# A change to a kernel

A Trainium2 kernel in raw Bass. Each change is traced through the code before it is run; then its result is given, and at the end why.

## The inputs

From the reference program:

~~~python
D_MODEL = 2048
BATCH = 1
SEQ = 256
DEPTH = 1
D_CONV = 512
N_CONV_GROUPS = 4
D_ATT = 1024
N_HEADS = 8
HEAD_DIM = 128
D_CFM = 512
N_CFM_GROUPS = 4
D_MIX = D_CONV + D_ATT + D_CFM
D_IN = 3 * D_CONV + 3 * D_ATT + 2 * D_CFM
SHORT_CONV_W = 3
CFM_CONV_W = 31
MOBA_BLOCK = 256
MOBA_TOPK = 3
Q_CHUNK = 64
N_GROUPS = 4
EXPERTS_PER_GROUP = 8
N_EXPERTS = N_GROUPS * EXPERTS_PER_GROUP
TOPK_IN_GROUP = 2
D_EXPERT = 512
ROW_BLOCK = 128
EPS = 1e-6
NEG = -1e30
kernel_name = 'hymba_parallel_conv_moba_conformer_hmoe'
_drawn_inputs = setup_inputs
def setup_inputs(seed: int = 0) -> dict:
    key = jax.random.key(seed)
    ks = jax.random.split(key, 20)
    L, D = DEPTH, D_MODEL
    def nrm(k, shape, scale):
        return jax.random.normal(k, shape, jnp.float32) * scale
    return {
        'x': nrm(ks[0], (BATCH, SEQ, D), 1.0),
        'norm1_g': 1.0 + nrm(ks[1], (L, D), 0.01),
        'w_in': nrm(ks[2], (L, D, D_IN), D ** -0.5),
        'conv_a_w': nrm(ks[3], (L, SHORT_CONV_W, D_CONV), SHORT_CONV_W ** -0.5),
        'conv_c_w': nrm(ks[4], (L, CFM_CONV_W, D_CFM), CFM_CONV_W ** -0.5),
        'conv_c_b': nrm(ks[5], (L, D_CFM), 0.01),
        'ln_c_g': 1.0 + nrm(ks[6], (L, D_CFM), 0.01),
        'ln_c_b': nrm(ks[7], (L, D_CFM), 0.01),
        'w_out': nrm(ks[8], (L, D_MIX, D), D_MIX ** -0.5),
        'norm2_g': 1.0 + nrm(ks[9], (L, D), 0.01),
        'router_g_w': nrm(ks[10], (L, D, N_GROUPS), D ** -0.5),
        'router_g_b': nrm(ks[11], (L, N_GROUPS), 0.01),
        'router_e_w': nrm(ks[12], (L, D, N_EXPERTS), D ** -0.5),
        'router_e_b': nrm(ks[13], (L, N_EXPERTS), 0.01),
        'w_gate': nrm(ks[14], (L, N_EXPERTS, D, D_EXPERT), D ** -0.5),
        'w_up': nrm(ks[15], (L, N_EXPERTS, D, D_EXPERT), D ** -0.5),
        'w_down': nrm(ks[16], (L, N_EXPERTS, D_EXPERT, D), D_EXPERT ** -0.5),
        'final_g': 1.0 + nrm(ks[17], (D,), 0.01),
    }
def setup_inputs(seed=0):
    import zlib
    import numpy as np
    out = dict(_drawn_inputs(seed))
    spreads = {}
    factors = {'norm1_g': 2.909,
     'conv_c_b': 3.441,
     'ln_c_g': 14.004,
     'ln_c_b': 49.054,
     'norm2_g': 3.218,
     'router_g_b': 8.883,
     'router_e_b': 19.693,
     'final_g': 180.779}
    for name, (base, spread) in spreads.items():
        noise = np.random.default_rng([zlib.crc32(name.encode()), seed]).standard_normal(out[name].shape)
        drawn = base * np.exp(spread * noise) if base else spread * noise
        out[name] = __import__('jax').numpy.asarray(drawn.astype(out[name].dtype))
    for name, factor in factors.items():
        out[name] = (out[name] * factor).astype(out[name].dtype)
    return out
~~~

## The kernel

This version passes the check below. Parts that the changes do not touch are left out, as marked.

~~~python
from contextlib import ExitStack
import concourse.bass as bass
from concourse import mybir
ALU = mybir.AluOpType
ACT = mybir.ActivationFunctionType
AX = mybir.AxisListType
F32 = mybir.dt.float32
F32R = mybir.dt.float32r
I32 = mybir.dt.int32
U32 = mybir.dt.uint32
P = 128
S = 256
T = S // P
D = 2048
C = D // P
NB = 512
J = NB // P
# ... lines 18 to 21 left out
E = GROUPS * PER_GROUP
SLOTS = 2 * S
W_ROWS = 64
OVER = SLOTS // W_ROWS - 1
HD = D // 2
# ... lines 27 to 29 left out
CW = C * NB // STAGES
MASKED = -3.0e33
COL_BG, COL_CG, COL_XV, COL_Q, COL_K, COL_V, COL_A, COL_GATE = 0, 512, 1024, 1536, 2560, 3584, 4608, 5120
FIRST_BLOCKS = [COL_A, COL_GATE, COL_CG, COL_XV, COL_BG]
N_FIRST = len(FIRST_BLOCKS)
# ... lines 35 to 48 stand in the diff
        def sem(name):
            return ctx.enter_context(nc.semaphore(name))
        x_tok = sb("x_tok", [P, T, D])
# ... lines 52 to 56 left out
        pick = sb("pick", [P, T, SLOTS], F32R)
        chosen = sb("chosen", [P, 3, T, E])
        starts = sb("starts", [P, E + OVER + 1])
        counts = sb("counts", [P, E + OVER])
# ... lines 61 to 67 left out
        ring = [sb(f"ring{k}", [P, PIECE]) for k in range(PIECES)]
        spare = sb("spare", [P, 2 * CW])
        ZC = S + TAPS_A - 1
# ... lines 71 to 78 left out
        zone_u = sb("zone_u", [P, max(Z0 + J * ZC, (C + 1) * SLOTS)])
        def u3(at, a_, b_, pat="p (a b) -> p a b"):
# ... lines 81 to 83 left out
        h_tok_c = zone_u[:, 0:T * D].rearrange("p (t k c) -> p t c k", t=T, c=C)
        h2T = u3(T * D, C, S)
        par = zone_u[0:N_PAR, T * D:T * D + NB]
        rg = zone_u[:, T * D + NB:T * D + NB + C * GROUPS]
        re = zone_u[:, T * D + 2 * NB:T * D + 2 * NB + C * E]
        qT, kT = u3(Q0, HALF_HEADS, S), u3(K0, HALF_HEADS, S)
        v_tok = u3(V0, T, NB)
        cvT, tmpT = u3(CV0, J, S), u3(TMP0, J, S)
        sqT = u3(TMP0, J, S)
        hcT, zT = u3(HC0, J, HCW), u3(Z0, J, ZC)
        logits = u3(TMP0, HALF_HEADS, SOFT)
        x_sorted = u3(0, C, SLOTS)
# ... lines 96 to 101 stand in the diff
        before = sb("before", [P, P])
        g1 = sb("g1", [P, C])
        g2 = sb("g2", [P, C])
        rbias = sb("rbias", [GROUPS + E, 1])
        small = sb("small", [P, 72])
        lg = sb("lg", [P, T, GROUPS + E])
        r4 = sb("r4", [P, 4, T, GROUPS])
        r8 = sb("r8", [P, 6, T, PER_GROUP])
        sq_parts = r8[:, 5, :, 0:D // NB]
# ... lines 111 to 127 stand in the diff
        silu_g = sb("silu_g", [P, NB])
        hidden = sb("hidden", [W_ROWS, NB])
        final_w = sb("final_w", [P, D])
# ... lines 131 to 133 left out
        bank = [ctx.enter_context(nc.psum_tensor(f"bank{i}", [P, NB], F32)) for i in range(8)]
# ... lines 135 to 139 left out
        lo_made = sem("lo_made")
        used = sem("used")
        consts = sem("consts")
# ... lines 143 to 175 left out
        y_act = sem("y_act")
# ... lines 177 to 204 left out
        tables_ready = sem("tables_ready")
        piece_loaded = [sem(f"piece_loaded{k}") for k in range(PIECES)]
        in_used = sem("in_used")
        down_used = sem("down_used")
        win_ready = sem("win_ready")
        silu_done = sem("silu_done")
        hidden_ready = sem("hidden_ready")
        turn_started = sem("turn_started")
# ... lines 213 to 227 stand in the diff
        def col(i, n=1):
            return small[:, i:i + n]
        SS, MS, RT_, RSTD = col(0, 2), col(2, 2), col(4, 2), col(6, 2)
        NMAX, ESUM, ERCP, MAX = (small[:, 8 * i:8 * i + 8] for i in range(1, 5))
        GM, GS, GR, PGRP, KM4 = (col(20 + 2 * i, 2) for i in range(5))
        EM, ES, ER, Q1, Q2, KM8 = (col(30 + 2 * i, 2) for i in range(6))
# ... lines 234 to 243 stand in the diff
        def chunk(n):
            return n + 1
        def columns(w, c0):
            return [w[:, m * CM:(m + 1) * CM, bass.ds(c0, NB)] for m in range(STAGES)]
# ... lines 248 to 255 stand in the diff
                    sp.wait_ge(lo_made, chunk(4 * b + (m - 4)))
                dst = stage[m][:, :]
                if len(src.shape) == 3:
                    dst = dst.rearrange("p (c n) -> p c n", c=CM)
                sp.dma_start(dst, src).then_inc(w_loaded[m], 16)
        def split_hi(act, b, br, m):
            act.wait_ge(w_loaded[m], b * 16 + 16)
            if not (isinstance(b, int) and 4 * b + m < PARTS):
                act.wait_ge(used, chunk(4 * b + (m - PARTS)))
            nc.scalar.activation(w_hi[(br + m) % PARTS][:, :], stage[m][:, :], ACT.Copy).then_inc(hi_made, 1)
        def split_lo(dve, b, br, m):
            i = (br + m) % PARTS
            dve.wait_ge(hi_made, chunk(4 * b + m))
            nc.vector.tensor_tensor(w_lo[i][:, :], stage[m][:, :], w_hi[i][:, :].bitcast(F32),
# ... lines 270 to 278 stand in the diff
            for t in range(T):
                sp.dma_start(x_tok[:, t, :], a["x"][0, t * P:(t + 1) * P, :]).then_inc(x_loaded[t], 16)
            for row, src in ((R_WA, a["conv_a_w"][0]), (R_WC, a["conv_c_w"][0]), (R_CB, a["conv_c_b"]),
                             (R_LG, a["ln_c_g"]), (R_LB, a["ln_c_b"])):
                sp.dma_start(par[row:row + src.shape[0], :], src).then_inc(par_loaded, 16)
            sp.dma_start(g1[:, :], a["norm1_g"][0].rearrange("(p c) -> p c", c=C)).then_inc(par_loaded, 16)
            for n, c0 in enumerate(FIRST_BLOCKS):
                load(sp, n, columns(w_in, c0))
                if n == 0:
                    sp.dma_start(g2[:, :], a["norm2_g"][0].rearrange("(p c) -> p c", c=C)).then_inc(router_loaded, 16)
                    sp.dma_start(rg[:, :], a["router_g_w"][0].rearrange("(p c) g -> p (c g)", c=C)).then_inc(router_loaded, 16)
                    sp.dma_start(re[:, :], a["router_e_w"][0].rearrange("(p c) g -> p (c g)", c=C)).then_inc(router_loaded, 16)
                    sp.dma_start(rbias[0:GROUPS, :], a["router_g_b"].rearrange("o g -> g o")).then_inc(router_loaded, 16)
                    sp.dma_start(rbias[GROUPS:, :], a["router_e_b"].rearrange("o g -> g o")).then_inc(router_loaded, 16)
            with sp.Fori(0, N_HALVES) as f:
                for m, c0 in enumerate((COL_Q, COL_K, COL_V)):
# ... lines 295 to 332 stand in the diff
                with sp.Fori(E, E + OVER) as t:
                    e = sp.value_load(over_i[0:1, bass.ds(t - E, 1)], min_val=0, max_val=E - 1)
                    load_expert(t, e)
            for t in range(T):
                for i, half in enumerate(FINAL_HALVES):
                    sp.wait_ge(fin_ready, 2 * t + i + 1)
                    sp.dma_start(out[t * P:(t + 1) * P, half], x_tok[:, t, half]).then_inc(stored, 16)
            sp.wait_ge(stored, 16 * 2 * T)
        @block.gpsimd
        def _(pool):
            step = [0]
            def link(ins):
# ... lines 345 to 351 stand in the diff
            pool.affine_select(out=ident[:, :], in_=ident[:, :], compare_op=ALU.not_equal, fill=1.0,
                               base=0, pattern=[[-1, P]], channel_multiplier=1).then_inc(consts, 1)
            pool.iota(bias_d[:, 0:P], pattern=[[1, P]], base=0, channel_multiplier=-1,
                      allow_small_or_imprecise_dtypes=True)
            link(pool.iota(bias_d[:, P:3 * P], pattern=[[1, 2 * P]], base=-P, channel_multiplier=-1,
                           allow_small_or_imprecise_dtypes=True))
            pool.affine_select(out=bias_d[:, 0:P], in_=bias_d[:, 0:P], compare_op=ALU.is_ge, fill=MASKED,
                               base=0, pattern=[[-1, P]], channel_multiplier=1).then_inc(consts, 1)
            pool.affine_select(out=bias_d[:, P:3 * P], in_=bias_d[:, P:3 * P], compare_op=ALU.is_ge, fill=MASKED,
                               base=P, pattern=[[-1, 2 * P]], channel_multiplier=1).then_inc(consts, 1)
            link(pool.memset(before[:, :], 1.0))
            pool.affine_select(out=before[:, :], in_=before[:, :], compare_op=ALU.is_ge, fill=0.0,
# ... lines 364 to 371 stand in the diff
            pool.tensor_copy(rw[:, :, 0:GROUPS], rg.rearrange("p (c g) -> p c g", c=C)).then_inc(rw_ready, 1)
            pool.tensor_copy(rw[:, :, GROUPS:], re.rearrange("p (c g) -> p c g", c=C)).then_inc(rw_ready, 1)
            pool.wait_ge(rw_ready, 2)
# ... lines 375 to 405 stand in the diff
            def link(ins):
                step[0] += 1
                ins.then_inc(act_step, 1)
                act.wait_ge(act_step, step[0])
# ... lines 410 to 412 left out
            for t in range(T):
                act.wait_ge(x_loaded[t], 16)
                nc.scalar.activation(h_tok[:, t, :], x_tok[:, t, :], ACT.Square, accum_out=SS[:, t:t + 1]).then_inc(sum_sq, 1)
# ... lines 416 to 434 left out
            def a_out():
                act.wait_ge(pads, 2)
                act.wait_ge(used, chunk(3))
                for j in range(J):
                    nc.scalar.activation(hcT[:, j, TAPS_C - 1:HCW], bank[j][:, 0:S], ACT.Copy).then_inc(proj_act, 1)
            def gate_out():
                act.wait_ge(used, chunk(7))
                for j in range(J):
                    nc.scalar.activation(tmpT[:, j, :], bank[4 + j][:, 0:S], ACT.Sigmoid).then_inc(proj_act, 1)
            def cg_out():
                act.wait_ge(used, chunk(11))
                for j in range(J):
                    nc.scalar.activation(zT[:, j, TAPS_A - 1:ZC], bank[j][:, 0:S], ACT.Copy).then_inc(proj_act, 1)
# ... lines 448 to 451 left out
            for j in range(J):
                act.wait_ge(y_f32, j + 1)
                nc.scalar.activation(yT_hi[:, j, :], tmpT[:, j, :], ACT.Copy).then_inc(y_hi_made, 1)
            with act.Fori(0, N_HALVES) as f:
# ... lines 456 to 460 left out
                act.wait_ge(used, chunk(4 * b0 + 3))
                for j in range(J):
                    nc.scalar.activation(qT[:, j, :], bank[4 + j][:, 0:S], ACT.Copy, scale=float(P) ** -0.5).then_inc(proj_act, 1)
# ... lines 464 to 472 left out
                for h in range(HALF_HEADS):
                    act.wait_ge(neg_max, g + (h + 1))
                    for lo, hi, i in ((0, P, 2 * h), (P, 3 * P, 2 * h + 1)):
                        nc.scalar.activation(logits[:, h, lo:hi], logits[:, h, lo:hi], ACT.Exp, bias=NMAX[:, i:i + 1],
                                             accum_out=ESUM[:, i:i + 1]).then_inc(exps, 1)
                split_hi(act, b0 + 3, nb, 0)
                split_hi(act, b0 + 3, nb, 1)
                act.wait_ge(used, chunk(4 * b0 + 11))
                for t in range(T):
                    nc.scalar.activation(v_tok[:, t, :], bank[4 + t][:, :], ACT.Copy).then_inc(proj_act, 1)
                for h in range(HALF_HEADS):
                    act.wait_ge(probs_turned, g + (h + 1))
                    nc.scalar.activation(logits[:, h, :], bank[TURN_BANK[h]][:, 0:SOFT], ACT.Copy).then_inc(probsT_ready, 1)
                for h in range(HALF_HEADS):
                    act.wait_ge(att_out, g + (h + 1))
                    nc.scalar.activation(yT_hi[:, bass.ds(g + (J + h), 1), :].rearrange("p a s -> p (a s)"),
                                         bank[OUT_BANK[h]][:, 0:S], ACT.Copy).then_inc(y_hi_made, 1)
                split_hi(act, b0 + 3, nb, 2)
            for j in range(J):
                act.wait_ge(ln_centred, j + 1)
                nc.scalar.activation(sqT[:, j, :], cvT[:, j, :], ACT.Square).then_inc(ln_square, 1)
# ... lines 494 to 500 left out
            for j in range(J):
                act.wait_ge(ln_out, j + 1)
                nc.scalar.activation(yT_hi[:, 3 * J + j, :], cvT[:, j, :], ACT.Copy).then_inc(y_hi_made, 1)
            nc.scalar.activation(warm[:, :], warm[:, :], ACT.Sqrt)
            def squares(b):
                for t in range(T):
                    act.wait_ge(mixed_added, 2 * b + t + 1)
                    nc.scalar.activation(zone_u[:, (2 * b + t) * NB:(2 * b + t + 1) * NB], x_tok[:, t, b * NB:(b + 1) * NB],
                                         ACT.Square, accum_out=sq_parts[:, t, b:b + 1]).then_inc(sq_made, 1)
# ... lines 510 to 521 left out
            for t in range(T):
                act.wait_ge(h_ready, T + t + 1)
                act.wait_ge(used, chunk(4 * MOE_BLOCK0 - 1))
                nc.scalar.activation(h2_hi[:, t, :], h_tok[:, t, :], ACT.Copy).then_inc(h2_hi_made, 1)
# ... lines 526 to 530 left out
            nc.scalar.activation(cntT, bank[5][0:E, 0:P], ACT.Copy).then_inc(cnt_copied, 1)
            for c in range(1, C, 2):
                act.wait_ge(sorted_done, c + 1)
                nc.scalar.activation(x_sorted[:, c, :], bank[c % 4][:, :], ACT.Copy,
                                     scale=g2[:, c:c + 1]).then_inc(sorted_act, 1)
# ... lines 536 to 579 stand in the diff
            def link(ins):
                step[0] += 1
                ins.then_inc(dve_step, 1)
                dve.wait_ge(dve_step, step[0])
            V = nc.vector
            def rstd_of(n):
                dve.wait_ge(sum_sq, 2 * n)
                V.tensor_scalar(MS, SS, 1.0 / D, EPS, ALU.mult, ALU.add).then_inc(mean_sq, 1)
                dve.wait_ge(root, n)
                link(V.reciprocal(RSTD, RT_))
            dve.sem_inc(att_copied, HALF_HEADS)
            rstd_of(1)
            for t in range(T):
                V.tensor_scalar(h_tok[:, t, :], x_tok[:, t, :], RSTD[:, t:t + 1], None, ALU.mult).then_inc(h_ready, 1)
# ... lines 594 to 609 left out
            def gated(m):
# ... lines 611 to 617 left out
                for j in range(J):
                    V.tensor_scalar(cvT[:, j, :], hcT[:, j, 0:S], parT[:, j, R_WC:R_WC + 1],
                                    parT[:, j, R_CB:R_CB + 1], ALU.mult, ALU.add).then_inc(conv_tap, 1)
            def taps(first, last):
                with dve.Fori(first, last) as i:
                    for j in range(J):
                        dve.wait_ge(conv_tap, i * J + (j + 1 - J))
                        V.scalar_tensor_tensor(cvT[:, j, :], hcT[:, j, bass.ds(i, S)], parT[:, j, bass.ds(i + R_WC, 1)],
                                               cvT[:, j, :], ALU.mult, ALU.add).then_inc(conv_tap, 1)
# ... lines 627 to 631 left out
            def xv_out(m):
                if m == 1:
                    dve.wait_ge(used, chunk(4 * 3 + 3))
# ... lines 635 to 662 left out
            with dve.Fori(0, N_HALVES) as f:
# ... lines 664 to 701 left out
                for h in range(HALF_HEADS):
                    dve.wait_ge(y_hi_made, g + (J + h + 1))
                    at = bass.ds(g + (J + h), 1)
# ... lines 705 to 725 left out
            def add_mixed(b):
                dve.wait_ge(used, chunk(4 * (OUT_BLOCK0 + b) + 3))
                for t in range(T):
                    at = x_tok[:, t, b * NB:(b + 1) * NB]
# ... lines 730 to 745 left out
            V.tensor_scalar(logitsT, bank[5][0:GROUPS + E, 0:S], rbias[:, 0:1], None, ALU.add).then_inc(lt_copied, 1)
# ... lines 747 to 752 left out
            V.tensor_tensor(r4[:, 0], lgrp, spread(GM, GROUPS), ALU.subtract).then_inc(rt_in, 1)
# ... lines 754 to 770 left out
            V.tensor_tensor(r8[:, 0], r8[:, 2], spread(EM, PER_GROUP), ALU.subtract).then_inc(rt_in, 1)
# ... lines 772 to 791 left out
            V.tensor_tensor(chosen[:, 2], chosen[:, 0], chosen[:, 1], ALU.add).then_inc(chosen_ready, 1)
            for t in range(T):
                dve.wait_ge(h2_hi_made, t + 1)
                V.tensor_tensor(h2_lo[:, t, :], h_tok[:, t, :], h2_hi[:, t, :].bitcast(F32),
                                ALU.subtract).then_inc(h2_lo_made, 1)
            dve.wait_ge(pos_done, 1)
            posv = bank[4][:, 128:128 + T * E].rearrange("p (t e) -> p t e", t=T)
            for k in range(2):
                link(V.tensor_tensor(r32[:, k], chosen[:, k], posv, ALU.mult))
                link(V.tensor_reduce(SLOT[:, k * T:(k + 1) * T], r32[:, k], AX.X, ALU.add))
            dve.wait_ge(consts, CONSTS + 1)
            for t in range(T):
# ... lines 804 to 825 stand in the diff
                link(V.tensor_copy(start, starts[:, 0:E]))
                for i in range(OVER):
                    link(V.scalar_tensor_tensor(mask, left, float(W_ROWS), ramp[:, :], ALU.is_gt, ALU.mult))
                    link(V.tensor_reduce(KOV[:, i:i + 1], mask, AX.X, ALU.max))
                    link(V.tensor_scalar(mask, ramp[:, :], KOV[:, i:i + 1], None, ALU.is_equal))
                    V.scalar_tensor_tensor(start, mask, float(W_ROWS), start, ALU.mult, ALU.add)
                    link(V.scalar_tensor_tensor(left, mask, -float(W_ROWS), left, ALU.mult, ALU.add))
                    link(V.tensor_tensor(now, mask, start, ALU.mult))
# ... lines 834 to 876 stand in the diff
                                           ALU.mult, ALU.mult).then_inc(fin_ready, 1)
        @block.tensor
        def _(pe):
            M = nc.tensor
# ... lines 881 to 896 left out
            pe.wait_ge(consts, FIRST_CONSTS)
# ... lines 898 to 903 left out
            def parts(b, br, m):
                pe.wait_ge(lo_made, chunk(4 * b + m))
# ... lines 906 to 911 left out
            def channels(b, br, banks, before_chunk=None):
                for m in range(STAGES):
# ... lines 914 to 916 left out
                    for j in range(J):
                        for i in range(CM):
                            c, at = m * CM + i, slice(i * NB + j * P, i * NB + (j + 1) * P)
# ... lines 920 to 922 left out
            def rows(b, br, banks, left_hi, left_lo, before_chunk=None):
                for m in range(STAGES):
# ... lines 925 to 927 left out
                    for i in range(CM):
                        c, at = m * CM + i, slice(i * NB, (i + 1) * NB)
# ... lines 930 to 941 left out
            with pe.Fori(0, N_HALVES) as f:
# ... lines 943 to 965 left out
                for h in range(HALF_HEADS):
# ... lines 967 to 970 left out
                    M.matmul(dst[:, P:S], v_tok[:, 1, hd], logits[:, h, 2 * P:SOFT], start=False, stop=True).then_inc(att_out, 1)
# ... lines 972 to 990 left out
            pe.wait_ge(mixed_added, 2 * (D // NB))
# ... lines 992 to 1005 left out
            pe.wait_ge(consts, CONSTS)
# ... lines 1007 to 1016 left out
            M.matmul(bank[4][:, 192:192 + E], cntT, before[0:E, 0:E], start=True, stop=True)
            for t in range(T):
                ins = M.matmul(bank[4][:, 224:224 + E], ones[:, :], chosen[:, 2, t, :], start=(t == 0), stop=(t == T - 1))
# ... lines 1020 to 1022 left out
            for c in range(C):
                if c >= 4:
                    pe.wait_ge(sorted_act if c % 2 else sorted_dve, (c - 4) // 2 + 1)
                for t in range(T):
                    M.matmul(bank[c % 4][:, :], h2_hi_c[:, t, c, :], pick[:, t, :], start=(t == 0), stop=False)
                    ins = M.matmul(bank[c % 4][:, :], h2_lo_c[:, t, c, :], pick[:, t, :], start=False, stop=(t == T - 1))
# ... lines 1029 to 1072 stand in the diff
    import numpy as np
    import concourse.bacc as bacc
    from concourse.bass_utils import run_bass_kernel_spmd
    nc = bacc.Bacc("TRN2", target_bir_lowering=False, num_devices=1)
    arrays, aps = {}, {}
    for name in _INS:
        arr = np.ascontiguousarray(inputs[name])
# ... lines 1080 to 1086 stand in the diff
~~~

## The check

Each version is built for the chip and then run in the instruction-level simulator with its race detector on. The run must end, and the outputs must be finite and agree with the reference within bounds. A version can fail by a data race, a semaphore race, a deadlock, NaN or inf, wrong values, a read of memory that it has not written, or a refusal by the build. The simulator fills memory that was never written with NaN and refuses most reads of bytes that still belong to an earlier tile.

## Change 1, to the kernel above

~~~diff
--- before.py
+++ after.py
@@ -35,14 +35,16 @@
 N_HALVES = N_HEADS // HALF_HEADS
 OUT_BLOCK0 = N_FIRST + 3 * N_HALVES
 MOE_BLOCK0 = OUT_BLOCK0 + D // NB
-PIECES = 6
-PIECE = C * NB // 2
+QUARTERS = 4
+PIECES = 2 * QUARTERS + J
+PIECE = C * NB // QUARTERS
+RETURNS = 2 * (D // NB)
 assert MOE_BLOCK0 % 3 == 0 and PARTS == 3 and C % STAGES == 0
 R_WA, R_WC = 0, TAPS_A
 R_CB = R_WC + TAPS_C
 R_LG, R_LB = R_CB + 1, R_CB + 2
 N_PAR = R_LB + 1
-def hybrid_moe_program(nc, a, out, y_sorted):
+def hybrid_moe_program(nc, a, out):
     with ExitStack() as ctx:
         def sb(name, shape, dt=F32):
             return ctx.enter_context(nc.sbuf_tensor(name, shape, dt))
@@ -96,6 +98,9 @@
         x_sorted_pad = zone_u[:, C * SLOTS:C * SLOTS + P]
         win = spare[:, 0:C * W_ROWS].rearrange("p (c n) -> p c n", c=C)
         hiddenT = spare[:, C * W_ROWS:C * W_ROWS + J * W_ROWS]
+        GA0 = C * W_ROWS + J * W_ROWS
+        gates_now = spare[:, GA0:GA0 + T * P].rearrange("p (t r) -> p t r", t=T)
+        gatesT = spare[:, GA0 + T * P:GA0 + 2 * T * P]
         ident = sb("ident", [P, P])
         warm = sb("warm", [1, 1])
         ones = sb("ones", [P, P])
@@ -111,17 +116,15 @@
         r32 = sb("r32", [P, 4, T, E])
         logitsT = zone_u[0:GROUPS + E, C * SLOTS + 2 * P:C * SLOTS + 2 * P + S]
         cntT = zone_u[0:E, C * SLOTS + P:C * SLOTS + 2 * P]
-        row_of = sb("row_of", [P, E + OVER])
+        rank = sb("rank", [P, T, E + OVER])
+        gate_of = sb("gate_of", [P, T, E + OVER])
+        pos = sb("pos", [P, T, E])
+        sq_final = sb("sq_final", [P, T, D // NB])
         ramp = sb("ramp", [P, E])
         iota_row = sb("iota_row", [P, SLOTS])
-        iota_p = sb("iota_p", [P, 1])
+        iota_win = sb("iota_win", [P, 2 * W_ROWS])
         start_i = sb("start_i", [1, E + OVER + 1], I32)
-        count_i = sb("count_i", [1, E + OVER], I32)
         over_i = sb("over_i", [1, 2 * OVER], I32)
-        row_i = sb("row_i", [P, E + OVER], I32)
-        row_now = sb("row_now", [P, 1], I32)
-        row_p = sb("row_p", [P, 3])
-        slot_i = sb("slot_i", [P, 2 * T], I32)
         with ExitStack() as mixers:
             y_hi, y_lo = (mixers.enter_context(nc.sbuf_tensor(n, [P, C * S], F32R)) for n in ("y_hi", "y_lo"))
         y_rows = sb("y_rows", [P, HD])
@@ -213,15 +216,14 @@
         hidden_turned = sem("hidden_turned")
         hiddenT_ready = sem("hiddenT_ready")
         y_dve = sem("y_dve")
-        row_ready = sem("row_ready")
-        y_stored = sem("y_stored")
-        store_started = sem("store_started")
-        rows_free = sem("rows_free")
         fg_loaded = sem("fg_loaded")
-        slot_ready = sem("slot_ready")
-        gathered = [[sem(f"gathered{k}_{t}") for t in range(T)] for k in range(2)]
+        gates_made = sem("gates_made")
+        gates_turned = sem("gates_turned")
+        gatesT_ready = sem("gatesT_ready")
+        scattered = sem("scattered")
+        returned = sem("returned")
+        fin_squared = sem("fin_squared")
         fin_ms = sem("fin_ms")
-        fin_added = sem("fin_added")
         fin_root = sem("fin_root")
         fin_ready = sem("fin_ready")
         stored = sem("stored")
@@ -234,10 +236,9 @@
         GATE1, GATE2, TOP = col(42, 2), col(44, 2), col(46, 2)
         SLOT = small[:, 48:52]
         KOV, NONE = small[:, 52:52 + OVER], small[:, 52 + OVER:52 + 2 * OVER]
-        ROW_Q, ROW_H, ROW_2 = (row_p[:, i:i + 1] for i in range(3))
         UPPER = slice(W_ROWS, 2 * W_ROWS)
         FINAL_HALVES = (slice(0, D // 2), slice(D // 2, D))
-        FIRST_CONSTS, CONSTS = 2, 7
+        FIRST_CONSTS, CONSTS = 2, 6
         w_in = a["w_in"][0].rearrange("(p c) n -> p c n", c=C)
         w_out = a["w_out"][0].rearrange("(c p) n -> p c n", p=P)
         CM = C // STAGES
@@ -248,8 +249,8 @@
         def expert_pieces(e):
             gate, up, down = (a[n][0][bass.ds(e, 1)].rearrange("e (p x) n -> p (e x n)", p=P)
                               for n in ("w_gate", "w_up", "w_down"))
-            first, second = slice(0, PIECE), slice(PIECE, 2 * PIECE)
-            return [gate[:, first], up[:, first], gate[:, second], up[:, second], down[:, first], down[:, second]]
+            quarter = [slice(q * PIECE, (q + 1) * PIECE) for q in range(QUARTERS)]
+            return [w[:, at] for at in quarter for w in (gate, up)] + [down[:, at] for at in quarter]
         def load(sp, b, chunks):
             for m, src in enumerate(chunks):
                 if not (isinstance(b, int) and b == 0):
@@ -270,9 +271,8 @@
                                     ALU.subtract).then_inc(lo_made, 1)
         def x_sorted_from(first):
             return zone_u[:, bass.ds(first, C * SLOTS)].rearrange("p (c n) -> p c n", c=C)[:, :, 0:W_ROWS]
-        def gathered_rows(k, t):
-            return ring[k][:, t * D:(t + 1) * D]
         SCORE_BANK, TURN_BANK, OUT_BANK = (6, 7, 0, 1), (2, 3, 6, 7), (4, 5, 0, 1)
+        BACK_BANK, LAST_BANK, BACK_ORDER = (1, 3, 6, 7), (0, 2, 4, 5), (0, 2, 1, 3)
         block = ctx.enter_context(nc.Block())
         @block.sync
         def _(sp):
@@ -295,38 +295,31 @@
                     load(sp, f * 3 + (N_FIRST + m), columns(w_in, f * NB + c0))
             def load_piece(k, src):
                 sp.dma_start(ring[k][:, :], src).then_inc(piece_loaded[k], 16)
-            def load_even_pieces(t, e):
-                pieces = expert_pieces(e)
-                sp.wait_ge(in_used, 2 * t - 1)
-                load_piece(0, pieces[0])
-                sp.wait_ge(in_used, 2 * t)
-                load_piece(2, pieces[2])
-                sp.wait_ge(down_used, 2 * t - 1)
-                load_piece(4, pieces[4])
             first_pieces = expert_pieces(0)
             for b in range(D // NB):
                 load(sp, OUT_BLOCK0 + b, columns(w_out, b * NB))
                 if b == 1:
                     sp.wait_ge(used, chunk(4 * OUT_BLOCK0 - 1))
-                    load_piece(0, first_pieces[0])
-                    load_piece(1, first_pieces[1])
-            sp.wait_ge(lo_made, chunk(4 * MOE_BLOCK0 - 1))
-            load_piece(2, first_pieces[2])
-            load_piece(3, first_pieces[3])
+                    for k in range(4):
+                        load_piece(k, first_pieces[k])
+            for k in range(4, 8):
+                sp.wait_ge(lo_made, chunk(4 * (MOE_BLOCK0 - 1) + k - 4))
+                load_piece(k, first_pieces[k])
             sp.wait_ge(used, chunk(4 * MOE_BLOCK0 - 1))
-            load_piece(4, first_pieces[4])
-            load_piece(5, first_pieces[5])
+            for k in range(8, PIECES):
+                load_piece(k, first_pieces[k])
             sp.wait_ge(sorted_done, C)
             sp.dma_start(final_w[:, :], a["final_g"].rearrange("(o d) -> o d", o=1).broadcast_to([P, D])).then_inc(fg_loaded, 16)
             def load_expert(t, e):
                 for k, src in enumerate(expert_pieces(e)):
-                    if k in (0, 2):
-                        sp.wait_ge(in_used, 2 * t + (k // 2 - 1))
-                    if k >= 4:
-                        sp.wait_ge(down_used, 2 * t + (k - 5))
+                    if k < 2 * QUARTERS:
+                        if k % 2 == 0:
+                            sp.wait_ge(in_used, QUARTERS * t + (k // 2 + 1 - QUARTERS))
+                    else:
+                        sp.wait_ge(down_used, J * t + (k - 2 * QUARTERS + 1 - J))
                     load_piece(k, src)
             with sp.Fori(1, E) as e:
-                load_even_pieces(e, e)
+                load_expert(e, e)
             sp.wait_ge(tables_ready, 1)
             flag = sp.value_load(over_i[0:1, OVER:OVER + 1], min_val=0, max_val=E)
             with sp.If(flag > 0):
@@ -345,7 +338,6 @@
                 step[0] += 1
                 ins.then_inc(pool_step, 1)
                 pool.wait_ge(pool_step, step[0])
-            pool.sem_inc(rows_free, 1)
             pool.memset(warm[:, :], 1.0).then_inc(warm_set, 1)
             pool.memset(ones[:, :], 1.0).then_inc(consts, 1)
             link(pool.memset(ident[:, :], 0.0))
@@ -364,8 +356,8 @@
                                base=-1, pattern=[[1, P]], channel_multiplier=-1).then_inc(consts, 1)
             pool.iota(ramp[:, :], pattern=[[-1, E]], base=E, channel_multiplier=0,
                       allow_small_or_imprecise_dtypes=True).then_inc(consts, 1)
-            pool.iota(iota_p[:, :], pattern=[[1, 1]], base=0, channel_multiplier=1,
-                      allow_small_or_imprecise_dtypes=True).then_inc(consts, 1)
+            pool.iota(iota_win[:, :], pattern=[[0, 2], [1, W_ROWS]], base=0, channel_multiplier=0,
+                      allow_small_or_imprecise_dtypes=True)
             pool.iota(iota_row[:, :], pattern=[[1, SLOTS]], base=0, channel_multiplier=0,
                       allow_small_or_imprecise_dtypes=True).then_inc(consts, 1)
             pool.wait_ge(router_loaded, 16 * 5)
@@ -375,31 +367,6 @@
             pool.wait_ge(turned, C // 2)
             pool.memset(zT[:, :, 0:TAPS_A - 1], 0.0).then_inc(pads, 1)
             pool.memset(hcT[:, :, 0:TAPS_C - 1], 0.0).then_inc(pads, 1)
-            halves = y_sorted.rearrange("s (h d) -> (s h) d", h=2)
-            def store_rows(t):
-                pool.wait_ge(y_act, t + 2)
-                pool.wait_ge(y_dve, t + 2)
-                pool.wait_ge(row_ready, t + 1)
-                pool.sem_inc(store_started, 1)
-                pool.indirect_dma_start(
-                    out=halves, out_offset=bass.IndirectOffsetOnAxis(ap=row_now[:, 0:1], axis=0),
-                    in_=y_rows[:, :], in_offset=None, bounds_check=2 * SLOTS - 1,
-                    oob_is_err=False).then_inc(y_stored, 16)
-                pool.wait_ge(y_stored, 16 * t + 16)
-                pool.sem_inc(rows_free, 1)
-            with pool.Fori(0, E) as e:
-                store_rows(e)
-            pool.wait_ge(tables_ready, 1)
-            flag = pool.value_load(over_i[0:1, OVER:OVER + 1], min_val=0, max_val=E)
-            with pool.If(flag > 0):
-                with pool.Fori(E, E + OVER) as t:
-                    store_rows(t)
-            for t in range(T):
-                for k in range(2):
-                    pool.indirect_dma_start(
-                        out=gathered_rows(k, t), out_offset=None, in_=y_sorted,
-                        in_offset=bass.IndirectOffsetOnAxis(ap=slot_i[:, k * T + t:k * T + t + 1], axis=0),
-                        bounds_check=SLOTS - 1, oob_is_err=True).then_inc(gathered[k][t], 16)
         @block.scalar
         def _(act):
             step = [0]
@@ -536,44 +503,47 @@
             def window(t):
                 first = act.value_load(start_i[0:1, bass.ds(t, 1)], min_val=0, max_val=SLOTS)
                 nc.scalar.activation(win, x_sorted_from(first), ACT.Copy).then_inc(win_ready, 1)
-            def load_odd(k, t):
-                act.dma_start(ring[k][:, :], expert_pieces(t)[k]).then_inc(piece_loaded[k], 16)
-            def expert_act(t, loads_next):
-                if loads_next:
-                    act.wait_ge(in_used, 2 * t + 1)
-                    load_odd(1, t + 1)
-                act.wait_ge(in_used, 2 * t + 2)
-                if loads_next:
-                    load_odd(3, t + 1)
+            def expert_act(t):
+                act.wait_ge(in_used, QUARTERS * t + QUARTERS)
                 nc.scalar.activation(silu_g[UPPER, :], bank[0][0:W_ROWS, :], ACT.Silu).then_inc(silu_done, 1)
                 window(t + 1)
-                act.wait_ge(down_used, 2 * t + 2)
-                if loads_next:
-                    load_odd(5, t + 1)
-                act.wait_ge(rows_free, t + 1)
+                act.wait_ge(gates_turned, t + 1)
+                nc.scalar.activation(gatesT, bank[4][:, 0:T * P], ACT.Copy).then_inc(gatesT_ready, 1)
+                act.wait_ge(down_used, J * t + J)
+                if not (isinstance(t, int) and t == 0):
+                    act.wait_ge(scattered, RETURNS * t)
                 nc.scalar.activation(y_rows[:, 0:NB], bank[4][:, :], ACT.Copy).then_inc(y_act, 1)
-            act.sem_inc(y_act, 1)
             act.wait_ge(starts_ready, 1)
             act.wait_ge(sorted_act, C // 2)
             act.wait_ge(sorted_dve, C // 2)
             window(0)
-            expert_act(0, True)
+            expert_act(0)
             act.wait_ge(tables_ready, 1)
-            with act.Fori(1, E - 1) as e:
-                expert_act(e, True)
-            expert_act(E - 1, False)
+            flag = act.value_load(over_i[0:1, OVER:OVER + 1], min_val=0, max_val=E)
+            with act.Fori(1, E) as e:
+                expert_act(e)
             nc.scalar.activation(warm[:, :], warm[:, :], ACT.Sqrt)
-            flag = act.value_load(over_i[0:1, OVER:OVER + 1], min_val=0, max_val=E)
             with act.If(flag > 0):
                 with act.Fori(E, E + OVER) as t:
-                    expert_act(t, False)
+                    expert_act(t)
                 nc.scalar.activation(warm[:, :], warm[:, :], ACT.Sqrt)
-            for t in range(T):
-                act.wait_ge(fin_added, t + 1)
-                nc.scalar.activation(zone_u[:, t * D:(t + 1) * D], x_tok[:, t, :], ACT.Square,
-                                     accum_out=SS[:, t:t + 1]).then_inc(fin_root, 1)
+                act.wait_ge(returned, RETURNS * (E + OVER) + RETURNS // 2)
+            def final_squares(t, i):
+                n = BACK_ORDER[i]
+                act.wait_ge(returned, RETURNS * (E - 1) + RETURNS // 2 + t * (D // NB) + i + 1)
+                nc.scalar.activation(zone_u[:, (4 * t + n) * NB:(4 * t + n + 1) * NB], x_tok[:, t, n * NB:(n + 1) * NB],
+                                     ACT.Square, accum_out=sq_final[:, t, n:n + 1]).then_inc(fin_squared, 1)
+            def final_root(t):
                 act.wait_ge(fin_ms, t + 1)
                 nc.scalar.activation(RT_[:, t:t + 1], MS[:, t:t + 1], ACT.Sqrt).then_inc(fin_root, 1)
+            for n in range(D // NB):
+                final_squares(0, n)
+            final_squares(1, 0)
+            final_squares(1, 1)
+            final_root(0)
+            final_squares(1, 2)
+            final_squares(1, 3)
+            final_root(1)
         @block.vector
         def _(dve):
             step = [0]
@@ -804,22 +774,21 @@
                 link(V.tensor_scalar(pick[:, t, :], iota_row[:, :], SLOT[:, t:t + 1], None, ALU.is_equal))
                 V.scalar_tensor_tensor(pick[:, t, :], iota_row[:, :], SLOT[:, T + t:T + t + 1], pick[:, t, :].bitcast(F32), ALU.is_equal,
                                        ALU.add).then_inc(pick_ready, 1)
-            link(V.tensor_copy(slot_i[:, :], SLOT))
             link(V.memset(starts[:, E + OVER:], 0.0))
             link(V.tensor_copy(starts[:, 0:E], bank[4][:, 192:192 + E]))
             link(V.tensor_copy(counts[:, 0:E], bank[4][:, 224:224 + E]))
             V.memset(x_sorted_pad, 0.0)
             V.tensor_copy(start_i[:, 0:E], starts[0:1, 0:E]).then_inc(starts_ready, 1)
-            link(V.tensor_scalar(ROW_H, iota_p[:, 0:1], float(W_ROWS), None, ALU.is_ge))
-            link(V.scalar_tensor_tensor(ROW_Q, ROW_H, -float(W_ROWS), iota_p[:, 0:1], ALU.mult, ALU.add))
-            link(V.scalar_tensor_tensor(ROW_2, ROW_Q, 2.0, ROW_H, ALU.mult, ALU.add))
+            V.tensor_copy(pos[:, :, :], posv)
+            for t in range(T):
+                V.tensor_tensor(rank[:, t, 0:E], posv[:, t, :], starts[:, 0:E], ALU.subtract)
+                link(V.tensor_scalar(gate_of[:, t, 0:E], chosen[:, 0, t, :], GATE1[:, t:t + 1], None, ALU.mult))
+            for t in range(T):
+                V.scalar_tensor_tensor(gate_of[:, t, 0:E], chosen[:, 1, t, :], GATE2[:, t:t + 1], gate_of[:, t, 0:E],
+                                       ALU.mult, ALU.add)
             for c in range(0, C, 2):
                 dve.wait_ge(sorted_done, c + 1)
                 V.tensor_scalar(x_sorted[:, c, :], bank[c % 4][:, :], g2[:, c:c + 1], None, ALU.mult).then_inc(sorted_dve, 1)
-            def row_table(at):
-                link(V.tensor_scalar(row_of[:, at], counts[:, at], ROW_Q, float(8 * SLOTS), ALU.is_le, ALU.mult))
-                link(V.scalar_tensor_tensor(row_of[:, at], starts[:, at], 2.0, row_of[:, at], ALU.mult, ALU.add))
-                link(V.tensor_scalar(row_i[:, at], row_of[:, at], ROW_2, None, ALU.add))
             def crowded_tables():
                 left, start, mask, now = (over[:, i, :] for i in range(4))
                 V.tensor_copy(left, counts[:, 0:E])
@@ -834,43 +803,71 @@
                     link(V.tensor_reduce(starts[:, E + i:E + i + 1], now, AX.X, ALU.add))
                     link(V.tensor_tensor(now, mask, left, ALU.mult))
                     link(V.tensor_reduce(counts[:, E + i:E + i + 1], now, AX.X, ALU.add))
-                row_table(slice(E, E + OVER))
                 V.tensor_copy(start_i[:, E:], starts[0:1, E:])
                 link(V.tensor_scalar(NONE, KOV, -1.0, float(E), ALU.mult, ALU.add))
                 link(V.tensor_scalar(NONE, NONE, float(E - 1), None, ALU.min))
                 link(V.tensor_copy(over_i[:, 0:OVER], NONE[0:1, :]))
                 link(V.tensor_copy(over_i[:, OVER:2 * OVER], KOV[0:1, :]))
                 V.engine_nop().then_inc(tables_ready, 1)
-            def expert_dve(t):
+            def made_gates(t):
+                if not (isinstance(t, int) and t == 0):
+                    dve.wait_ge(gates_turned, t)
+                for h in range(T):
+                    V.tensor_scalar(gates_now[:, h, :], iota_win[:, :], rank[:, h, bass.ds(t, 1)], gate_of[:, h, bass.ds(t, 1)],
+                                    ALU.is_equal, ALU.mult).then_inc(gates_made, 1)
+            def return_rows(t, h, banks):
+                for i, n in enumerate(BACK_ORDER):
+                    dve.wait_ge(scattered, RETURNS * t + (4 * h + i + 1))
+                    at = x_tok[:, h, n * NB:(n + 1) * NB]
+                    V.tensor_tensor(at, at, bank[banks[n]][:, :], ALU.add).then_inc(returned, 1)
+            def hidden_rows(t):
                 dve.wait_ge(silu_done, t + 1)
                 V.tensor_tensor(hidden[:, :], silu_g[UPPER, :], bank[0][UPPER, :], ALU.mult).then_inc(hidden_ready, 1)
                 dve.wait_ge(hidden_turned, t + 1)
                 V.tensor_copy(hiddenT, bank[2][:, 0:J * W_ROWS]).then_inc(hiddenT_ready, 1)
-                dve.wait_ge(rows_free, t + 1)
-                V.tensor_copy(row_now[:, :], row_i[:, bass.ds(t, 1)]).then_inc(row_ready, 1)
-                dve.wait_ge(down_used, 2 * t + 2)
+            def upper_rows(t):
+                dve.wait_ge(down_used, J * t + J)
+                if not (isinstance(t, int) and t == 0):
+                    dve.wait_ge(scattered, RETURNS * t)
                 V.tensor_copy(y_rows[:, NB:HD], bank[5][:, :]).then_inc(y_dve, 1)
-            dve.sem_inc(y_dve, 1)
-            row_table(slice(0, E))
+            dve.sem_inc(returned, RETURNS // 2)
+            made_gates(0)
             crowded_tables()
-            with dve.Fori(0, E) as e:
-                expert_dve(e)
+            hidden_rows(0)
+            upper_rows(0)
             flag = dve.value_load(over_i[0:1, OVER:OVER + 1], min_val=0, max_val=E)
+            with dve.Fori(1, E) as e:
+                made_gates(e)
+                return_rows(e - 1, 0, BACK_BANK)
+                hidden_rows(e)
+                return_rows(e - 1, 1, BACK_BANK)
+                upper_rows(e)
+            return_rows(E - 1, 0, BACK_BANK)
+            return_rows(E - 1, 1, LAST_BANK)
             with dve.If(flag > 0):
+                mask, now, kept = r32[:, 0, 0, :], r32[:, 1, :, :], r32[:, 2, 0, 0:2 * T]
+                for i in range(OVER):
+                    link(V.tensor_scalar(mask, ramp[:, :], KOV[:, i:i + 1], None, ALU.is_equal))
+                    every = mask.unsqueeze(1).broadcast_to([P, T, E])
+                    link(V.tensor_tensor(now, pos[:, :, :], every, ALU.mult))
+                    link(V.tensor_reduce(kept[:, 0:T], now, AX.X, ALU.add))
+                    V.tensor_scalar(rank[:, :, E + i], kept[:, 0:T], starts[:, E + i:E + i + 1], None, ALU.subtract)
+                    link(V.tensor_tensor(now, gate_of[:, :, 0:E], every, ALU.mult))
+                    link(V.tensor_reduce(gate_of[:, :, E + i], now, AX.X, ALU.add))
                 with dve.Fori(E, E + OVER) as t:
-                    expert_dve(t)
-            for t in range(T):
-                dve.wait_ge(gathered[0][t], 16)
-                link(V.scalar_tensor_tensor(x_tok[:, t, :], gathered_rows(0, t), GATE1[:, t:t + 1],
-                                            x_tok[:, t, :], ALU.mult, ALU.add))
-                dve.wait_ge(gathered[1][t], 16)
-                V.scalar_tensor_tensor(x_tok[:, t, :], gathered_rows(1, t), GATE2[:, t:t + 1],
-                                       x_tok[:, t, :], ALU.mult, ALU.add).then_inc(fin_added, 1)
+                    made_gates(t)
+                    hidden_rows(t)
+                    upper_rows(t)
+                    return_rows(t, 0, BACK_BANK)
+                    return_rows(t, 1, BACK_BANK)
             dve.wait_ge(fg_loaded, 16)
-            for t in range(T):
-                dve.wait_ge(fin_root, 2 * t + 1)
+            def final_mean(t):
+                dve.wait_ge(fin_squared, (D // NB) * (t + 1))
+                link(V.tensor_reduce(SS[:, t:t + 1], sq_final[:, t, :], AX.X, ALU.add))
                 V.tensor_scalar(MS[:, t:t + 1], SS[:, t:t + 1], 1.0 / D, EPS, ALU.mult, ALU.add).then_inc(fin_ms, 1)
-                dve.wait_ge(fin_root, 2 * t + 2)
+            for t in range(T):
+                final_mean(t)
+                dve.wait_ge(fin_root, t + 1)
                 link(V.reciprocal(RSTD[:, t:t + 1], RT_[:, t:t + 1]))
                 for half in FINAL_HALVES:
                     V.scalar_tensor_tensor(x_tok[:, t, half], x_tok[:, t, half], RSTD[:, t:t + 1], final_w[:, half],
@@ -1029,44 +1026,89 @@
                 ins.then_inc(sorted_done, 1)
             pe.wait_ge(sorted_act, C // 2)
             pe.wait_ge(sorted_dve, C // 2)
-            def expert_pe(t):
-                pe.wait_ge(win_ready, t + 1)
-                for half in range(2):
-                    pe.wait_ge(piece_loaded[2 * half], 16 * t + 16)
-                    pe.wait_ge(piece_loaded[2 * half + 1], 16 * t + 16)
-                    for i in range(C // 2):
-                        c, at = half * (C // 2) + i, slice(i * NB, (i + 1) * NB)
-                        M.matmul(bank[0][0:W_ROWS, :], win[:, c, :], ring[2 * half][:, at], start=(c == 0), stop=(c == C - 1))
-                        ins = M.matmul(bank[0][UPPER, :], win[:, c, :], ring[2 * half + 1][:, at],
-                                       start=(c == 0), stop=(c == C - 1))
-                    ins.then_inc(in_used, 1)
+            def gate_up(t, q):
+                for k in (2 * q, 2 * q + 1):
+                    pe.wait_ge(piece_loaded[k], 16 * t + 16)
+                for i in range(C // QUARTERS):
+                    c, at = q * (C // QUARTERS) + i, slice(i * NB, (i + 1) * NB)
+                    M.matmul(bank[0][0:W_ROWS, :], win[:, c, :], ring[2 * q][:, at], start=(c == 0), stop=(c == C - 1))
+                    ins = M.matmul(bank[0][UPPER, :], win[:, c, :], ring[2 * q + 1][:, at], start=(c == 0), stop=(c == C - 1))
+                ins.then_inc(in_used, 1)
+            def turn_gates(t):
+                pe.wait_ge(gates_made, T * t + T)
+                if not (isinstance(t, int) and t == 0):
+                    pe.wait_ge(y_act, t)
+                for h in range(T):
+                    ins = M.transpose(bank[4][:, h * P:(h + 1) * P], gates_now[:, h, :], ident[:, :])
+                ins.then_inc(gates_turned, 1)
+            def turn_hidden(t):
                 pe.wait_ge(hidden_ready, t + 1)
                 pe.sem_inc(turn_started, 1)
                 for j in range(J):
                     ins = M.transpose(bank[2][:, j * W_ROWS:(j + 1) * W_ROWS],
                                       hidden[:, :].rearrange("p (k j) -> p j k", j=J)[:, j, :], ident[0:W_ROWS, 0:W_ROWS])
                 ins.then_inc(hidden_turned, 1)
+            def down(t):
+                pe.wait_ge(gatesT_ready, t + 1)
                 pe.wait_ge(hiddenT_ready, t + 1)
+                if not (isinstance(t, int) and t == 0):
+                    pe.wait_ge(y_dve, t)
+                for j in range(J):
+                    pe.wait_ge(piece_loaded[2 * QUARTERS + j], 16 * t + 16)
+                    for n in range(2):
+                        for upper in range(2):
+                            at = (2 * upper + n) * NB
+                            ins = M.matmul(bank[4 + n][upper * W_ROWS:(upper + 1) * W_ROWS, :],
+                                           hiddenT[:, j * W_ROWS:(j + 1) * W_ROWS], ring[2 * QUARTERS + j][:, at:at + NB],
+                                           start=(j == 0), stop=(j == J - 1))
+                    ins.then_inc(down_used, 1)
+            def scatter(t, h, banks):
+                pe.wait_ge(gatesT_ready, t + 1)
                 pe.wait_ge(y_act, t + 1)
                 pe.wait_ge(y_dve, t + 1)
-                for half in range(2):
-                    pe.wait_ge(piece_loaded[4 + half], 16 * t + 16)
-                    for i in range(J // 2):
-                        j = half * (J // 2) + i
-                        for n in range(2):
-                            for upper in range(2):
-                                at = i * D + (2 * upper + n) * NB
-                                ins = M.matmul(bank[4 + n][upper * W_ROWS:(upper + 1) * W_ROWS, :],
-                                               hiddenT[:, j * W_ROWS:(j + 1) * W_ROWS], ring[4 + half][:, at:at + NB],
-                                               start=(j == 0), stop=(j == J - 1))
-                    ins.then_inc(down_used, 1)
-            with pe.Fori(0, E) as e:
-                expert_pe(e)
+                for n in BACK_ORDER:
+                    rows_at = UPPER if n >= 2 else slice(0, W_ROWS)
+                    at = (n % 2) * NB
+                    M.matmul(bank[banks[n]][:, :], gatesT[rows_at, h * P:(h + 1) * P], y_rows[rows_at, at:at + NB],
+                             start=True, stop=True).then_inc(scattered, 1)
+            def banks_free(t, h):
+                pe.wait_ge(returned, RETURNS * t + (4 * h + RETURNS // 2))
+            pe.wait_ge(win_ready, 1)
+            for q in range(QUARTERS):
+                gate_up(0, q)
+            turn_gates(0)
+            turn_hidden(0)
+            down(0)
             pe.wait_ge(tables_ready, 1)
             flag = pe.value_load(over_i[0:1, OVER:OVER + 1], min_val=0, max_val=E)
+            with pe.Fori(1, E) as e:
+                pe.wait_ge(win_ready, e + 1)
+                gate_up(e, 0)
+                gate_up(e, 1)
+                banks_free(e - 1, 0)
+                scatter(e - 1, 0, BACK_BANK)
+                gate_up(e, 2)
+                gate_up(e, 3)
+                banks_free(e - 1, 1)
+                scatter(e - 1, 1, BACK_BANK)
+                turn_gates(e)
+                turn_hidden(e)
+                down(e)
+            banks_free(E - 1, 0)
+            scatter(E - 1, 0, BACK_BANK)
+            scatter(E - 1, 1, LAST_BANK)
             with pe.If(flag > 0):
                 with pe.Fori(E, E + OVER) as t:
-                    expert_pe(t)
+                    pe.wait_ge(win_ready, t + 1)
+                    banks_free(t, 0)
+                    for q in range(QUARTERS):
+                        gate_up(t, q)
+                    turn_gates(t)
+                    turn_hidden(t)
+                    down(t)
+                    for h in range(T):
+                        banks_free(t, h)
+                        scatter(t, h, BACK_BANK)
 _INS = ["x", "norm1_g", "w_in", "conv_a_w", "conv_c_w", "conv_c_b", "ln_c_g", "ln_c_b", "w_out", "norm2_g",
         "router_g_w", "router_g_b", "router_e_w", "router_e_b", "w_gate", "w_up", "w_down", "final_g"]
 def kernel(**inputs):
@@ -1080,7 +1122,6 @@
         arrays[f"in_{name}"] = arr
         aps[name] = nc.dram_tensor(f"in_{name}", arr.shape, mybir.dt.from_np(arr.dtype), kind="ExternalInput").ap()
     out = nc.dram_tensor("out", (1, S, D), F32, kind="ExternalOutput").ap()
-    y_sorted = nc.dram_tensor("y_sorted", (SLOTS, D), F32, kind="Internal").ap()
-    hybrid_moe_program(nc, aps, out[0], y_sorted)
+    hybrid_moe_program(nc, aps, out[0])
     result = run_bass_kernel_spmd(nc, [arrays], core_ids=[0])
     return result.results[0]["out"]
~~~

### Trace

1. Hunks in order.
- Constants: `PIECES` 6 to 12, `PIECE` 4096 to 2048 columns, `RETURNS` = 8; `y_sorted` leaves the signature.
- `spare`: adds `gates_now`, `gatesT`.
- Tiles: adds `rank`, `gate_of`, `pos`, `sq_final`, `iota_win`; removes the row tables.
- Semaphores: store/gather ones out; `gates_made`, `gates_turned`, `gatesT_ready`, `scattered`, `returned`, `fin_squared` in.
- `CONSTS` 7 to 6; `expert_pieces` in quarters; `BACK_BANK`, `LAST_BANK`, `BACK_ORDER`.
- SP: all expert loads. Pool: stores and gathers removed.
- ACT: `expert_act`, final squares. DVE: gates, returns, overflow tables, final mean. PE: quarters, gate transposes, scatter matmuls.

2. Space. Ring: 12 x 2048 x 4 = 98304 bytes, as 6 x 4096 x 4 was. New tiles: 312 + 312 + 256 + 32 + 512 = 1424 bytes; removed about 500. Growth is under 1 KiB and the total cannot be formed. In `spare` (4096 columns) win takes 1024, hiddenT 256, gates 512, ending at 1792. Semaphores grow by two; their full list is left out.

3. Do early ring loads overwrite live bytes? The lines that place stage, `w_hi` and `w_lo` are left out. The old waits gate columns 0:8192 by `used` before the out blocks, the next 8192 by the last `lo_made`, the next 8192 by the last `used`. New pieces 0-3, 4-7 and 8-11 cover the same column ranges. Piece 4+m waits `lo_made` at `chunk(4 * (MOE_BLOCK0 - 1) + m)`, the last use of `stage[m]` if stage fills those four 2048-column pieces. CW is 2048, which fits.

4. Load counts. Expert 1, k=0 waits `in_used` 4+(0+1-4)=1; k=6 waits 4; k=8 waits `down_used` 1; k=11 waits 4. Expert 31, k=0 waits 121, met by `gate_up(30, 0)`. Odd pieces follow their even partner, whose increment comes after the up matmul too. `piece_loaded[k]` has one transfer outstanding, so 16t+16 means full landing. Column layout: gate piece q holds channels 4q..4q+3, matching `c = q * 4 + i`; down piece j is row j of each partition, 2048 wide, matching `at`.

5. Constants. Increments: ones, ident, two bias_d, before, ramp = 6, then iota_row = 7. PE waits 6, DVE waits `CONSTS + 1` = 7. `iota_win` has no increment but precedes iota_row on Pool; every Q7 core finishes its own share in order, so iota_row's completion covers it. The pattern gives 2 x 64 = 128 elements for 128 columns.

6. Are `rank` and `gate_of` ready for `made_gates(0)`? The last `gate_of` write carries no link. The following `sorted_dve` increments come later on DVE's strict FIFO; PE at c=14 waits `sorted_dve` 6, and DVE then waits `sorted_done` 15. That loop through PE orders the read. The `gate_of` in-place second term follows a linked first term. `rank` has one PSUM operand.

7. Does `gates_now` overwrite something still read? `spare` ahead of that point is in the freed weight area by the column count in step 3; DVE has passed `used` of the last out block in `add_mixed`. The lines placing `h2_hi` are left out. Its size, 4096 columns, equals y_hi, and final_w's wait for `sorted_done` C suits an overlay there, so no printed line puts it in `spare`.

8. Meaning of the gates. `posv` gives global slots (used to match `iota_row`), so minus `starts` it is the row in the window. `(iota_win == rank) * gate_of` places the gate at r and r+64. Unchosen tokens have gate 0. Transposed, gatesT[64:128] duplicates the lower rows. The scatter multiplies y_rows lower for n=0,1 and UPPER for n=2,3; down put output column block 2*upper+n in bank 4+n. Blocks agree. Both operands start at partition 0 or 64.

9. Banks 4 and 5. `turn_gates(1)` waits `y_act` 1: the initial increment is removed, so 1 is expert 0's copy. Down waits gatesT_ready t+1 and `y_dve` t. gatesT is overwritten after `gates_turned`, whose transposes follow `scatter(t-1, 1)` in PE order, and TensorE completes matmuls in order. For t=0, `gates_made` 2 follows DVE's reads of `posv`.

10. Banks 1, 3, 6, 7. `returned` starts at 4. `banks_free(0,0)` needs 4; (0,1) needs 8, i.e. four real returns; (15,0) needs 124, i.e. 120 real. So each refill waits for all earlier reads. Could two row tiles meet in a bank? The Trainium skill's PSUM page warns of that; each of the four scatters has its own bank. First use of 1 and 3 follows sorted_act and sorted_dve; earlier evacuation of 6 and 7 rests partly on left-out lines, with `mixed_added` awaited.

11. Last expert: `scatter(31, 1, LAST_BANK)` writes 0, 4, 2, 5. Banks 0 and 2 were read before hiddenT_ready 32, banks 4 and 5 before y_act and y_dve 32. DVE reads by the same `banks[n]`.

12. Can the loop block? At e=1 DVE makes gates (needs gates_turned 1), then waits scattered 1..4. PE reaches `scatter(0, 0)` after two quarters; win_ready 2 comes from ACT before its y_rows copy, and y_act, y_dve 1 follow `down(0)`. DVE then waits silu_done 2, needing quarters 2 and 3, which precede the second scatter. PE's (0,1) needs returned 8, already given. turn_gates and turn_hidden follow; DVE copies hiddenT, returns half 1, and `upper_rows` waits scattered 8 and down_used 8. Every wait is met. Middle trips repeat it.

13. y_rows reuse: ACT and DVE wait scattered 8t, the end of expert t-1's scatters. x_tok successive adds are ordered through returned, PE, scattered.

14. Final part. Square (0, first) waits 8*31+4+1 = 253: four initial, 248 for earlier experts, one new. Last waits 260. ACT overwrites x_sorted space after its own window(32); y_act to scattered to returned closes that reuse. DVE waits fin_squared 4 then 8; ACT root(0) needs fin_ms 1, which needs only the first four squares. fin_root 1, 2 match. No cycle.

15. Overflow path. `banks_free(32,0)` needs 260, so LAST_BANK reads are done before bank 0 refills. Rank uses pos times mask minus the overflow start; absent entries get gate 0. Shapes [P,T] and [P,T,E] agree. `unsqueeze` with `broadcast_to` must be accepted at build; no printed use confirms it on an SBUF view.

16. No fault was found. The riskiest new access is DVE's read of the scatter banks while PE refills them; `pe.wait_ge(returned, RETURNS * t + (4 * h + RETURNS // 2))` closes it. Left are unseen placement and builder acceptance. A pass is the expected result.

Verdict before the run: it passes the check (chance of passing: 82 in 100).

### Result

The version deadlocked.

~~~text
DeadlockException: Deadlock detected!
simulate(): machine quiescent with 20 timeline(s) still parked — deadlock:
  core 0 I-1017: parked on SemWait { wait: SyncWait { sync_type: semaphore, id: 203, ant_name: Some("fin_ms"), wait_mode: sem_ge_imm, wait_value: Some(1), wait_reg: None }, receive_overhead_ns: 8 }
  core 0 I-2647: parked on SemWait { wait: SyncWait { sync_type: semaphore, id: 135, ant_name: Some("dve_step"), wait_mode: sem_ge_imm, wait_value: Some(150), wait_reg: None }, receive_overhead_ns: 7 }
[cut]
~~~

## Trying a fix

The message, cut after two of 20 parked timelines, shows I-1017 waiting for `fin_ms` 1 and I-2647 for `dve_step` 150. `final_root(0)` waits for `fin_ms`; on DVE that increment follows `final_mean`'s link. `link` raises `step[0]` while the program is built, but its increment happens only when the instruction runs. Change 1 put a loop of five links under `dve.If(flag > 0)`, with OVER = 512 // 64 - 1 = 7: 35 steps. When no expert overflows, the branch is skipped, yet later link waits still count all 35. A repair can make built and executed counts agree on both paths. Running this loop before the `If` does so without another semaphore or an else arm. No other printed link stands inside an `If` or `Fori`.

~~~diff
--- before.py
+++ after.py
@@ -845,14 +845,14 @@
             return_rows(E - 1, 0, BACK_BANK)
             return_rows(E - 1, 1, LAST_BANK)
+            mask, now, kept = r32[:, 0, 0, :], r32[:, 1, :, :], r32[:, 2, 0, 0:2 * T]
+            for i in range(OVER):
+                link(V.tensor_scalar(mask, ramp[:, :], KOV[:, i:i + 1], None, ALU.is_equal))
+                every = mask.unsqueeze(1).broadcast_to([P, T, E])
+                link(V.tensor_tensor(now, pos[:, :, :], every, ALU.mult))
+                link(V.tensor_reduce(kept[:, 0:T], now, AX.X, ALU.add))
+                V.tensor_scalar(rank[:, :, E + i], kept[:, 0:T], starts[:, E + i:E + i + 1], None, ALU.subtract)
+                link(V.tensor_tensor(now, gate_of[:, :, 0:E], every, ALU.mult))
+                link(V.tensor_reduce(gate_of[:, :, E + i], now, AX.X, ALU.add))
             with dve.If(flag > 0):
-                mask, now, kept = r32[:, 0, 0, :], r32[:, 1, :, :], r32[:, 2, 0, 0:2 * T]
-                for i in range(OVER):
-                    link(V.tensor_scalar(mask, ramp[:, :], KOV[:, i:i + 1], None, ALU.is_equal))
-                    every = mask.unsqueeze(1).broadcast_to([P, T, E])
-                    link(V.tensor_tensor(now, pos[:, :, :], every, ALU.mult))
-                    link(V.tensor_reduce(kept[:, 0:T], now, AX.X, ALU.add))
-                    V.tensor_scalar(rank[:, :, E + i], kept[:, 0:T], starts[:, E + i:E + i + 1], None, ALU.subtract)
-                    link(V.tensor_tensor(now, gate_of[:, :, 0:E], every, ALU.mult))
-                    link(V.tensor_reduce(gate_of[:, :, E + i], now, AX.X, ALU.add))
                 with dve.Fori(E, E + OVER) as t:
                     made_gates(t)
~~~

All 35 links now run on either path, so `final_mean` gets its `dve_step` count and can raise `fin_ms`. Without overflow `KOV` is 0, no `ramp` entry matches, and only unused overflow columns are written. The inputs `pos`, `gate_of`, `starts` and `KOV` are already written, and no space is added. The risk is a fault in the final squares, output or numerical values that the deadlock hid; their counts agree on a recount, so a pass is likely. Chance of passing: 88 in 100.

The patched version passed the check.

The pass confirms that the deadlock is gone and that the moved loop builds and runs; overflow was not shown to occur, and the patched version was not run on a chip. It cures the fault. It gives up skipping the table work: 42 vector instructions now run on both paths. The forecast's "only unused overflow columns are written" omits the scratch tiles in `r32`. The loop could also stand right after `crowded_tables()`.

## Why change 1 failed

At every wait of a helper that counts at build time, the increments that have run must agree with its count on every path. That holds where each counted instruction executes exactly once, where the path not taken makes up the same increments, or where nothing after the branch waits on that semaphore. The rule comes from the code of `link`. Before the change, the branch held only a call of `expert_dve`, which has no `link`. A chip would hang too whenever the branch is skipped: the Trainium skill's page on debugging hangs names unsatisfiable semaphore waits as a usual cause.

The trace in hindsight. Step 15 is where it failed. It went through the overflow path as if taken and checked `banks_free(32,0)`, ranks and shapes, never asking what the skipped path leaves behind. None of its lines counts `dve_step`.

Step 14 had already closed the tail with "No cycle". It matched `fin_squared`, `fin_ms` and `fin_root`, but passed over the `link` around `V.tensor_reduce(SS[:, t:t + 1], ...)`, which stands between `fin_squared` and `fin_ms`. Its clause that `fin_ms` 1 "needs only the first four squares" is therefore false: it also needs the wait of that `link` to pass. No cycle is needed for a deadlock of this kind. The final claim "No fault was found" falls with it, and so does step 16's list of what is left, which names only unseen placement and builder acceptance. Step 2 is false on a side point: the diff removes ten semaphores, counting the four of `gathered`, and adds six, so they shrink by four and do not "grow by two". That has no part in the deadlock.

The printed code was enough: the helper's plain Python counter, the runtime `If`, and a further use of the helper after it. With slots spread over 32 experts, 512 / 32 = 16 rows on average against `W_ROWS` = 64, the skipped path was the one to trace first.

To carry over. When a change adds calls inside a runtime branch to a helper that keeps a build-time semaphore count, trace the branch as skipped and compare the next wait after it with the increments that really happen.
